# A change to a kernel

A Trainium2 kernel in raw Bass. Each change is traced through the code before it is run; then its result is given, and at the end why.

## The inputs

From the reference program:

~~~python
D_MODEL = 1024
BATCH = 1
SEQ = 256
DEPTH = 1
DEC_BATCH = 8
DEC_SEQ = 1
PAST_LEN = 2048
PAGE_SIZE = 128
GLA_HEADS = 4
GLA_KEY_WIDTH = D_MODEL // 2
GLA_VAL_WIDTH = D_MODEL
GLA_DK = GLA_KEY_WIDTH // GLA_HEADS
GLA_DV = GLA_VAL_WIDTH // GLA_HEADS
GLA_GATE_RANK = 16
GLA_GATE_TAU = 16.0
GLA_CHUNK = 64
RG_WIDTH = D_MODEL
RG_BLOCKS = 8
RG_BLOCK_W = RG_WIDTH // RG_BLOCKS
CONV_W = 4
RG_C = 8.0
N_BRANCH = 2
N_IN = 2 * GLA_KEY_WIDTH + 2 * GLA_VAL_WIDTH + GLA_GATE_RANK + RG_WIDTH + N_BRANCH * D_MODEL
N_EXPERTS = 32
TOP_K = 4
D_EXPERT = D_MODEL
SWIGLU_LIMIT = 7.0
SWIGLU_ALPHA = 1.702
MOE_BLOCK = 128
DEEPNORM_ALPHA = (2.0 * DEPTH) ** 0.25
DEEPNORM_BETA = (8.0 * DEPTH) ** -0.25
LN_EPS = 1e-5
kernel_name = 'gla_rglru_moe_deepnorm_step'
~~~

The reference program's inputs, by name, type and shape:

~~~text
x_prompt: float32 [1, 256, 1024]
x_sample: float32 [8, 1, 1024]
state_gla: float32 [1, 8, 4, 128, 256]
state_rglru: float32 [1, 8, 1024]
state_conv: float32 [1, 8, 3, 1024]
ln1_g: float32 [1, 1024]
ln1_b: float32 [1, 1024]
w_in: float32 [1, 1024, 6160]
gla_w_a2: float32 [1, 16, 512]
gla_b_a: float32 [1, 512]
gla_norm_g: float32 [1, 1024]
rg_conv_w: float32 [1, 4, 1024]
rg_conv_b: float32 [1, 1024]
rg_w_a: float32 [1, 8, 128, 128]
rg_b_a: float32 [1, 1024]
rg_w_x: float32 [1, 8, 128, 128]
rg_b_x: float32 [1, 1024]
rg_lambda: float32 [1, 1024]
b_merge: float32 [1, 2048]
w_branch: float32 [1, 2, 1024, 1024]
w_o: float32 [1, 1024, 1024]
ln2_g: float32 [1, 1024]
ln2_b: float32 [1, 1024]
router_w: float32 [1, 1024, 32]
router_b: float32 [1, 32]
moe_w_gu: float32 [1, 32, 1024, 2048]
moe_b_gu: float32 [1, 32, 2048]
moe_w_down: float32 [1, 32, 1024, 1024]
moe_b_down: float32 [1, 32, 1024]
~~~

## The kernel

This version passes the check below. Parts that the changes do not touch are left out, as marked.

~~~python
from contextlib import ExitStack
import concourse.bass as bass
from concourse import mybir
F32 = mybir.dt.float32
BF16 = mybir.dt.bfloat16
I32 = mybir.dt.int32
ALU = mybir.AluOpType
ACT = mybir.ActivationFunctionType
AX_X = mybir.AxisListType.X
P = 128
D = 1024
NB = D // P
SEQ, DEC = 256, 8
T = SEQ + DEC
H, DK, DV = 4, 128, 256
CH = 64
NCH = SEQ // CH
RANK = 16
CW = 4
CIN = CW - 1 + SEQ + DEC * CW
COUT = CIN - (CW - 1)
E = 32
CAP = 64
PAIRS = E // 2
PASSES = -(-T // CAP)
F = D
ALPHA = 2.0 ** 0.25
EPS = 1e-5
LIMIT, SWISH = 7.0, 1.702
TILES = [(0, P), (P, P), (2 * P, DEC)]
NT = len(TILES)
FAR = 4096.0
WCOL = 256
SLOT = NB * T
PACK = {}
# ... lines 36 to 41 left out
NPACK = _at
OUT_CONVP, OUT_CONVS, OUT_HP, OUT_HS = 0, 24, 24 + 192, 24 + 192 + 8
NOUT = OUT_HS + NB * DEC
# ... lines 45 to 58 left out
def build(nc, xT, w_in, w_branch, w_o, gla_w_a2, rg_w_a, rg_w_x, state_gla, pack, b_gu, ln1_g, ln1_b, ln2_g, ln2_b,
# ... lines 60 to 67 left out
    def add_tiles(name, matrix, col, blocks):
        for b in range(0, blocks, 2):
            tiles.append((name, b, matrix, col + b * P))
    add_tiles("xr", w_in[0], xr0, NB)
# ... lines 72 to 76 left out
    add_tiles("b1", w_branch[0, 1], 0, NB)
    add_tiles("b0", w_branch[0, 0], 0, NB)
    add_tiles("wo", w_o[0], 0, NB)
    tile_of = {f"{n}{b + j}": (i, j) for i, (n, b, _, _) in enumerate(tiles) for j in range(2)}
    with ExitStack() as ctx:
        def sb(name, shape, dt=F32):
            return ctx.enter_context(nc.sbuf_tensor(name, shape, dt))
        def ps(name, shape):
            return ctx.enter_context(nc.psum_tensor(name, shape, F32))
        def sem(name):
            return ctx.enter_context(nc.semaphore(name))
        gu_w = sb("gu_w", [P, NB, 2 * F])
        dn_w = sb("dn_w", [P, NB, D])
        ring = dn_w[:, :, :].rearrange("p (s a) n -> p s (a n)", a=2).rearrange("p s (k n) -> p s k n", n=WCOL)
        gate_w = gu_w[:, 7, :].rearrange("p (w n d) -> p w n d", w=2, n=NB)
        dstate = [gu_w[:, 5 + i // 2, (i % 2) * D:(i % 2 + 1) * D] for i in range(4)]
        x_in = sb("x_in", [P, NB, T])
        arena = sb("arena", [P, 10 * SLOT])
        def slot(i, first=0, size=SLOT):
            return arena[:, i * SLOT + first:i * SLOT + first + size]
        def blocks(ap, n):
            return ap.rearrange("p (n t) -> p n t", n=n)
        HALF = H * T
        cin = blocks(slot(0, 0, NB * CIN), NB)
        xc = blocks(slot(2), NB)
        rgate = blocks(slot(3), NB)
        igate = blocks(slot(4), NB)
        decay = blocks(slot(5), NB)
        root = blocks(slot(6), NB)
        ctmp = slot(6, 0, 2 * COUT).rearrange("p (a n) -> p a n", a=2)
# ... lines 107 to 135 left out
        HF = F // 2
# ... lines 137 to 147 left out
        b3 = slot(1, 1024, F).bitcast(BF16)[0:3 * E, :]
        braw = gu_w[0:3 * E, 4, :]
        y2 = slot(0, 0, NT * D).rearrange("p (t n) -> p t n", t=NT)
        consts = sb("consts", [P, NPACK])
        def con(name):
            a, w = PACK[name]
            return consts[:, a:a + w]
# ... lines 155 to 157 left out
        before = sb("before", [P, P])
# ... lines 159 to 162 left out
        low_w = sb("low_w", [P, NB, RANK])
# ... lines 164 to 194 left out
        NRX = (PASSES + 1) * E
# ... lines 196 to 205 left out
        GATE, UP, DOWN, ACTT = (pool4[:, i, :] for i in range(4))
        GATH, SCAT, SCAT2 = ub, ob, ub
        last_bank = [ub[:, 0, :], ub[:, 1, :], ob[:, 1, :], pool4[:, 2, :], pool4[:, 3, :], ob[:, 0, :]]
        tile_in = [sem(f"tile_in{i}") for i in range(4)]
        filled = [sem(f"filled{i}") for i in range(4)]
        drained = [sem(f"drained{i}") for i in range(4)]
        x_landed, pack_in, low_in, a2_in, gate_in = (sem(n) for n in ("x_landed", "pack_in", "low_in", "a2_in", "gate_in"))
        ln_in, ln2_in, rb_in, bdn_in = (sem(n) for n in ("ln_in", "ln2_in", "rb_in", "bdn_in"))
        dst_in = [sem(f"dst_in{i}") for i in range(4)]
        dst_out = [sem(f"dst_out{i}") for i in range(4)]
# ... lines 216 to 232 left out
        braw_in, b3_step, oh_ready = sem("braw_in"), sem("b3_step"), sem("oh_ready")
# ... lines 234 to 245 left out
        def bank(name):
            return pool4[:, job[name] % 4, :]
        def open_job(eng, name):
            i = job[name]
            if i >= 4:
                eng.wait_ge(drained[i % 4], i // 4)
        def wait_filled(eng, name):
            eng.wait_ge(filled[job[name] % 4], job[name] // 4 + 1)
        def wait_drained(eng, name):
            eng.wait_ge(drained[job[name] % 4], job[name] // 4 + 1)
        fl = lambda name: filled[job[name] % 4]
        dr = lambda name: drained[job[name] % 4]
        class Steps:
            def __init__(self, eng, s):
                self.eng, self.s, self.n, self.base = eng, s, 0, 0
            def done(self, ins):
                ins.then_inc(self.s, 1)
                self.n += 1
            def settle(self):
                self.eng.wait_ge(self.s, self.base + self.n)
        def moe_loops(eng, body):
            with eng.Fori(0, PAIRS) as pair:
                body(pair, pair)
            eng.wait_ge(flag_done, 1)
            over = eng.value_load(flag[0:1, 0:1], min_val=0, max_val=1)
            with eng.If(over == 1):
                with eng.Fori(1, PASSES) as turn:
                    with eng.Fori(0, PAIRS) as pair:
                        body(turn * PAIRS + pair, pair)
        block = ctx.enter_context(nc.Block())
        @block.sync
        def _(sp):
            sp.dma_start(x_in[:, :, :], xT).then_inc(x_landed, 16)
            for i, (name, b, matrix, col) in enumerate(tiles):
                if i >= 4:
                    former = tiles[i - 4]
                    wait_filled(sp, f"{former[0]}{former[1] + 1}")
                sp.dma_start(ring[:, i % 4, :, :],
                             matrix[:, col:col + WCOL].rearrange("(k p) n -> p k n", p=P)).then_inc(tile_in[i % 4], 16)
                if i == 0:
                    sp.dma_start(consts[:, :], pack).then_inc(pack_in, 16)
                    sp.dma_start(low_w[:, :, :], w_in[0, :, low0:low0 + RANK].rearrange("(k p) n -> p k n", p=P)
                                 ).then_inc(low_in, 16)
                    sp.dma_start(a2[:, :], gla_w_a2[0]).then_inc(a2_in, 16)
                if i == 2:
                    for part in range(3):
                        sp.dma_start(braw[part * E:(part + 1) * E, :], b_gu[0]).then_inc(braw_in, 16)
                if i == 1:
                    sp.dma_start(gate_w[:, 0, :, :], rg_w_a[0].rearrange("n c d -> c n d")).then_inc(gate_in, 16)
                    sp.dma_start(gate_w[:, 1, :, :], rg_w_x[0].rearrange("n c d -> c n d")).then_inc(gate_in, 16)
            sp.wait_ge(b3_step, 9)
            for i in range(4):
                sp.wait_ge(dst_out[i], 32)
            def body(it, pair):
                for j in range(2):
                    n = it * 2 + j
                    for k in range(NB):
                        sp.wait_ge(gu_used, n * NB + k + 1)
                        sp.dma_start(gu_w[:, k, :], w_gu[0, bass.ds(pair * 2 + j, 1), k * P:(k + 1) * P, :]
                                     .rearrange("e p n -> (e p) n")).then_inc(gu_in[k], 16)
                    for k in range(NB):
                        sp.wait_ge(dn_used, n * NB + k + 1)
                        sp.dma_start(dn_w[:, k, :], w_down[0, bass.ds(pair * 2 + j, 1), k * P:(k + 1) * P, :]
                                     .rearrange("e p n -> (e p) n")).then_inc(dn_in[k], 16)
            moe_loops(sp, body)
            for t, (first, rows) in enumerate(TILES):
                sp.wait_ge(y2_done, t + 1)
                dst = y_prompt[0, first:first + rows, :] if t < 2 else y_sample.rearrange("b s d -> (b s) d")
                sp.dma_start(dst, y2[0:rows, t, :]).then_inc(stored, 16)
            sp.wait_ge(stored, 16 * NT)
        @block.gpsimd
        def _(pool):
# ... lines 318 to 336 left out
            for part in range(3):
                pool.wait_ge(pool_c, 10 + part)
                g.iota(which[part * E:(part + 1) * E, :], pattern=[[0, CAP]], base=0, channel_multiplier=1,
                       allow_small_or_imprecise_dtypes=True).then_inc(pool_c, 1)
            pool.wait_ge(pool_c, 13)
            g.iota(eid[:, 0:E], pattern=[[1, E]], base=0, channel_multiplier=0,
                   allow_small_or_imprecise_dtypes=True).then_inc(pool_c, 1)
            pool.wait_ge(pool_c, 14)
            g.memset(eid[:, E:E + 1], 0.0).then_inc(pool_c, 1)
            pool.wait_ge(braw_in, 48)
            n = 0
            for part in range(3):
                r = slice(part * E, (part + 1) * E)
                if n:
                    pool.wait_ge(b3_step, n)
                for _ in range(part):
                    g.tensor_copy(b3[r, :], braw[r, :]).then_inc(b3_step, 1)
                    pool.wait_ge(b3_step, n + 1)
                    g.tensor_tensor(braw[r, :], braw[r, :], b3[r, :], ALU.subtract).then_inc(b3_step, 1)
                    n += 2
                    pool.wait_ge(b3_step, n)
                g.tensor_copy(b3[r, :], braw[r, :]).then_inc(b3_step, 1)
                n += 1
            pool.wait_ge(b3_step, n)
            pool.wait_ge(pool_c, 15)
            for b in range(DEC):
                i = b % 4
                if b >= 4:
                    pool.wait_ge(d_done, b - 3)
                    pool.wait_ge(od_full, b - 3)
                    pool.dma_start(gla_sample[0, b - 4].rearrange("h p v -> p h v"),
                                   dstate[i].rearrange("p (h v) -> p h v", h=H)).then_inc(dst_out[i], 16)
                    pool.wait_ge(dst_out[i], 16)
                pool.dma_start(dstate[i].rearrange("p (h v) -> p h v", h=H),
                               state_gla[0, b].rearrange("h p v -> p h v")).then_inc(dst_in[i], 16)
                if b == 3:
                    pool.dma_start(rb[:, :], router_b.partition_broadcast(P).rearrange("p a e -> p (a e)")).then_inc(rb_in, 16)
            for b in range(4, DEC):
                pool.wait_ge(d_done, b + 1)
                pool.wait_ge(od_full, b + 1)
                pool.dma_start(gla_sample[0, b].rearrange("h p v -> p h v"),
# ... lines 378 to 401 left out
            for i, t in enumerate((2, 0, 1)):
                rows = TILES[t][1]
                y = rest[t][0:rows, :]
                if t == 2:
                    pool.wait_ge(xp_hi, 2)
                    g.tensor_tensor(y, x1[0:rows, t, :], xparts[t][0][0:rows, :], ALU.subtract).then_inc(xp_r1_small, 1)
                else:
                    pool.wait_ge(xp_r2, i)
                pool.wait_ge(xp_mid, i + 1)
                g.tensor_tensor(y, y, xparts[t][1][0:rows, :], ALU.subtract).then_inc(xp_r2, 1)
            for i in range(4):
                pool.wait_ge(dst_out[i], 32)
        @block.tensor
        def _(pe):
            mm = nc.tensor.matmul
            def project(name, rhs):
                i, half = tile_of[name]
                pe.wait_ge(tile_in[i % 4], 16 * (i // 4 + 1))
                open_job(pe, name)
                for k in range(NB):
                    last = mm(bank(name)[:, 0:T], ring[:, i % 4, k, half * P:(half + 1) * P], rhs[:, k, :],
                              start=(k == 0), stop=(k == NB - 1))
                last.then_inc(fl(name), 1)
            def turn(name, pieces):
                open_job(pe, name)
                for out, in_ in pieces:
                    rows = in_.shape[0]
                    last = nc.tensor.transpose(out, in_, ident[0:rows, 0:rows])
                last.then_inc(fl(name), 1)
            pe.wait_ge(x_landed, 16)
            for n in range(NB):
                project(f"xr{n}", x_in)
            open_job(pe, "low")
            pe.wait_ge(low_in, 16)
            for k in range(NB):
                last = mm(bank("low")[0:RANK, 0:T], low_w[:, k, :], x_in[:, k, :], start=(k == 0), stop=(k == NB - 1))
            last.then_inc(fl("low"), 1)
            for n in range(H):
                project(f"k{n}", x_in)
            pe.wait_ge(gate_in, 32)
            for n in range(NB):
                pe.wait_ge(conv_done, n + 1)
                for w, name in enumerate((f"r{n}", f"i{n}")):
                    open_job(pe, name)
                    mm(bank(name)[:, 0:T], gate_w[:, w, n, :], xc[:, n, :], start=True, stop=True).then_inc(fl(name), 1)
            for n in range(H):
                project(f"q{n}", x_in)
            for n in range(NB):
                project(f"v{n}", x_in)
            wait_drained(pe, "low")
            pe.wait_ge(a2_in, 16)
            for h in range(H):
                open_job(pe, f"z{h}")
                mm(bank(f"z{h}")[:, 0:T], a2[:, h * DK:(h + 1) * DK], lowT[:, :], start=True, stop=True
                   ).then_inc(fl(f"z{h}"), 1)
            for n in range(NB):
                project(f"g{n}", x_in)
            pe.wait_ge(pool_c, 10)
            for n in range(NB):
                wait_drained(pe, f"v{n}")
# ... lines 462 to 471 left out
            for c in range(NCH):
                p0, cols = (c % 2) * CH, slice(c * CH, (c + 1) * CH)
                for h in range(H):
                    g = 2 * h + c // 2
                    last = mm(bank("sc")[p0:p0 + CH, g * CH:(g + 1) * CH], ke[:, h, cols], qe[:, h, cols],
                              start=True, stop=True)
            last.then_inc(fl("sc"), 1)
            def chunk(c):
                t, p0, cols = c // 2, (c % 2) * CH, slice(c * CH, (c + 1) * CH)
                rows = slice(p0, p0 + CH)
                if c == 2:
                    pe.wait_ge(o_read, 1)
                for h in range(H):
                    out = ob[rows, h // 2, (h % 2) * DV:(h % 2 + 1) * DV]
                    if c:
                        pe.wait_ge(s_done, (c - 1) * H + h + 1)
                    last = mm(out, scs[rows, 2 * h + t, :], vtok[rows, t, h * DV:(h + 1) * DV],
                              start=True, stop=(c == 0))
                    if c:
                        last = mm(out, qe[:, h, cols], Sg[:, h, :], start=False, stop=True)
                last.then_inc(o_full, 1)
                for h in range(H):
                    if c and h % 2 == 0:
                        pe.wait_ge(s_done, (c - 1) * H + h + 2)
                    last = mm(ub[:, h // 2, (h % 2) * DV:(h % 2 + 1) * DV], kdt[rows, t, h * DK:(h + 1) * DK],
                              vtok[rows, t, h * DV:(h + 1) * DV], start=True, stop=True)
                    if h % 2:
                        last.then_inc(u_full, 1)
            for name in [f"vt{t}{s}" for t in range(NT) for s in range(2)] + [f"kt{t}" for t in range(NT)] + ["sc"]:
                wait_drained(pe, name)
            for c in range(NCH):
                chunk(c)
                project(f"m{2 * c}", x_in)
                project(f"m{2 * c + 1}", x_in)
            pe.wait_ge(o_read, 2)
            for b in range(DEC):
                pe.wait_ge(km_done, b + 1)
# ... lines 509 to 512 left out
                    last = mm(ub[:, h // 2, (h % 2) * DV:(h % 2 + 1) * DV], km[:, b % 2, h * DK:(h + 1) * DK],
                              vtok[0:DEC, 2, h * DV:(h + 1) * DV], start=True, stop=True)
                last.then_inc(d_full, 1)
                project(f"m{NB + b}", x_in)
                pe.wait_ge(d_done, b + 1)
                for n in range(NB):
                    h, col = n // 2, (n % 2) * P
# ... lines 520 to 556 left out
            def logits(k):
                wait_drained(pe, f"xt{k}")
                return mm(ob[0:E, 0, 0:T], router_w[:, k, :], x1T[:, k, :], start=(k == 0), stop=(k == NB - 1))
# ... lines 560 to 580 left out
            def gather():
                for n in range(NB):
                    for t in range(NT):
                        for part in range(3):
                            last = mm(GATH[:, n // 4, n % 4 * P:(n % 4 + 1) * P], xparts[t][part][:, n * P:(n + 1) * P],
                                      pick[:, t, :], start=(t == 0 and part == 0), stop=(t == NT - 1 and part == 2))
                last.then_inc(gath_done, 1)
            def turn_weights(done):
                for t, (first, rows) in enumerate(TILES):
                    last = nc.tensor.transpose(SCAT[:, 0, first:first + rows], wpick[0:rows, t, :],
                                               ident[0:rows, 0:rows])
                last.then_inc(done, 1)
# ... lines 593 to 597 left out
            def body(it, pair):
                for j in range(2):
                    n = it * 2 + j
                    if j == 0:
                        pe.wait_ge(xg_ready, it + 1)
                    pe.wait_ge(gu_read, n + 1)
                    pe.wait_ge(oh_ready, n + 1)
                    quarters = [((GATE, UP)[f // 2][f % 2 * CAP:(f % 2 + 1) * CAP, :], slice(f * HF, (f + 1) * HF))
                                for f in range(4)]
                    for out, cols in quarters:
                        mm(out, oh[:, :], b3[:, cols], start=True, stop=False)
                    for k in range(NB):
                        pe.wait_ge(gu_in[k], n * 16 + 16)
                        for out, cols in quarters:
                            last = mm(out, xg[:, k, j * CAP:(j + 1) * CAP], gu_w[:, k, cols],
                                      start=False, stop=(k == NB - 1))
                        last.then_inc(gu_used, 1)
                    if j == 0:
                        pe.wait_ge(wpicked, it + 1)
                        pe.wait_ge(scat_read, it * 5 + 1)
                        turn_weights(scat_done)
                        pe.wait_ge(eo_ready, n + 1)
                        for d in range(4):
                            pe.wait_ge(scat_read, it * 5 + 2 + max(d - 1, 0))
                            for x in range(2):
                                last = mm((SCAT, SCAT2)[d % 2][:, x, 0:T], eo[:, (2 * d + x) * P:(2 * d + x + 1) * P],
                                          swT, start=True, stop=True)
                            last.then_inc(scat_done, 1)
                    else:
                        pe.wait_ge(picked, it + 2)
                        pe.wait_ge(scat_read, it * 5 + 6)
                        gather()
                    pe.wait_ge(act_ready, n + 1)
                    for c in range(4):
                        last = nc.tensor.transpose(ACTT[:, c * P:(c + 1) * P], act_s[:, c * P:(c + 1) * P], ident[:, :])
                    last.then_inc(act_tr, 1)
                    pe.wait_ge(actt_ready, n + 1)
                    pe.wait_ge(eo_ready, n + 1)
                    for k in range(NB):
                        pe.wait_ge(dn_in[k], n * 16 + 16)
                        for s in range(2):
                            last = mm(DOWN[s * CAP:(s + 1) * CAP, :], act_t[:, k % 4, k // 4 * CAP:(k // 4 + 1) * CAP],
                                      dn_w[:, k, s * HF:(s + 1) * HF], start=(k == 0), stop=(k == NB - 1))
                        last.then_inc(dn_used, 1)
# ... lines 642 to 661 left out
        def _(sc):
            me = Steps(sc, act)
            a = nc.scalar.activation
            sc.wait_ge(pack_in, 16)
            me.done(a(sp_[:, 0, :], con("lam"), ACT.Abs))
            me.settle()
            me.done(a(sp_[:, 0, :], sp_[:, 0, :], ACT.Exp, scale=-1.0))
            me.settle()
            a(sp_[:, 1, :], sp_[:, 0, :], ACT.Ln, bias=1.0).then_inc(z_ln, 1)
            for n in range(NB):
                wait_filled(sc, f"xr{n}")
                nc.scalar.copy(cin[:, n, CW - 1:CW - 1 + SEQ], bank(f"xr{n}")[:, 0:SEQ])
                nc.scalar.copy(cin[:, n, 2 * (CW - 1) + SEQ:CIN:CW], bank(f"xr{n}")[:, SEQ:T]).then_inc(dr(f"xr{n}"), 1)
            wait_filled(sc, "low")
            nc.scalar.copy(lowT[:, :], bank("low")[0:RANK, 0:T]).then_inc(dr("low"), 1)
            for h in range(H):
                wait_filled(sc, f"k{h}")
                nc.scalar.copy(kT[:, h, :], bank(f"k{h}")[:, 0:T]).then_inc(dr(f"k{h}"), 1)
            for n in range(NB):
                for name, dst, bias in ((f"r{n}", rgate, "b_r"), (f"i{n}", igate, "b_i")):
                    wait_filled(sc, name)
                    a(dst[:, n, :], bank(name)[:, 0:T], ACT.Sigmoid, bias=con(bias)[:, n:n + 1]).then_inc(dr(name), 1)
            for h in range(H):
                wait_filled(sc, f"q{h}")
                nc.scalar.mul(qT[:, h, :], bank(f"q{h}")[:, 0:T], DK ** -0.5).then_inc(dr(f"q{h}"), 1)
            sc.wait_ge(z_min, 1)
            for n in range(NB):
                wait_drained(sc, f"r{n}")
            for n in range(NB):
# ... lines 691 to 693 left out
            for n in range(4):
                wait_filled(sc, f"v{n}")
                nc.scalar.copy(vT[:, n, :], bank(f"v{n}")[:, 0:T]).then_inc(dr(f"v{n}"), 1)
            sc.wait_ge(rg_root, 1)
            a(root, root, ACT.Sqrt).then_inc(rg_rooted, 1)
            for n in range(4, NB):
                wait_filled(sc, f"v{n}")
                nc.scalar.copy(vT[:, n, :], bank(f"v{n}")[:, 0:T]).then_inc(dr(f"v{n}"), 1)
            sc.wait_ge(rg_done, 2)
            for h in range(H):
                wait_filled(sc, f"z{h}")
                a(zb[:, h, :], bank(f"z{h}")[:, 0:T], ACT.Abs, bias=con("b_a")[:, h:h + 1]).then_inc(z_abs, 1)
# ... lines 706 to 714 left out
            for n in range(NB):
                wait_filled(sc, f"g{n}")
                a(gT[:, n, :], bank(f"g{n}")[:, 0:T], ACT.Sigmoid).then_inc(gsig, 1)
            for t, (first, rows) in enumerate(TILES):
                for s in range(2):
                    name = f"vt{t}{s}"
                    wait_filled(sc, name)
                    nc.scalar.copy(vtok[0:rows, t, s * 512:(s + 1) * 512], bank(name)[0:rows, :]).then_inc(dr(name), 1)
            def merge_gate(n):
                wait_filled(sc, f"m{n}")
                dst = mgla[:, n, :] if n < NB else mrg[:, n - NB, :]
                a(dst, bank(f"m{n}")[:, 0:T], ACT.Sigmoid, bias=con("b_merge")[:, n:n + 1]).then_inc(dr(f"m{n}"), 1)
            sc.wait_ge(gla_in, 5)
            for name in ("kt0", "kt1", "kt2"):
                wait_filled(sc, name)
            for c in range(NCH):
                if c % 2 == 1:
                    sc.wait_ge(o_full, c + 1)
                    nc.scalar.copy(otok[:, c // 2, :], ob[:, :, :].rearrange("p a n -> p (a n)")).then_inc(o_read, 1)
                merge_gate(2 * c)
                merge_gate(2 * c + 1)
            for b in range(DEC):
                merge_gate(NB + b)
            sc.wait_ge(od_full, DEC)
            nc.scalar.copy(odT[:, :, :].rearrange("p n b -> p (n b)"), ob[:, 0, 0:NB * DEC]).then_inc(od_sb, 1)
            sc.wait_ge(o_var, 1)
            a(rs[:, 0, 0:2 * H], rs[:, 0, 0:2 * H], ACT.Sqrt).then_inc(o_std, 1)
            for s in range(2):
                wait_filled(sc, f"od{s}")
                nc.scalar.copy(otok[0:DEC, 2, s * 512:(s + 1) * 512], bank(f"od{s}")[0:DEC, :]).then_inc(dr(f"od{s}"), 1)
            sc.wait_ge(o_var, 2)
            a(rs[0:DEC, 0, 2 * H:3 * H], rs[0:DEC, 0, 2 * H:3 * H], ACT.Sqrt).then_inc(o_std, 1)
# ... lines 747 to 755 left out
            def x1_hi(t):
                rows = TILES[t][1]
                if t == 2:
                    sc.wait_ge(x1_small, 2)
                    sc.wait_ge(xp_zero, 3)
                else:
                    sc.wait_ge(x1_done, t + 1)
                nc.scalar.copy(xparts[t][0][0:rows, :], x1[0:rows, t, :]).then_inc(xp_hi, 1)
            def x1_mid(t):
                rows = TILES[t][1]
                if t == 2:
                    sc.wait_ge(xp_r1_small, 1)
                else:
                    sc.wait_ge(xp_r1, t + 1)
                nc.scalar.copy(xparts[t][1][0:rows, :], rest[t][0:rows, :]).then_inc(xp_mid, 1)
# ... lines 771 to 791 left out
            def body(it, pair):
                for j in range(2):
                    n = it * 2 + j
                    sc.wait_ge(gclip, n + 1)
                    a(sbuf_, gbuf, ACT.Sigmoid, scale=SWISH).then_inc(sig_done, 1)
                    sc.wait_ge(act_tr, n + 1)
                    nc.scalar.copy(act_t, ACTT.rearrange("p (c s) -> p c s", c=4)).then_inc(actt_ready, 1)
                    if j == 1:
                        sc.wait_ge(gath_done, it + 2)
                        nc.scalar.copy(xg, GATH[:, :, :].rearrange("p a n -> p (a n)").rearrange("p (n c) -> p n c", n=NB)
                                       ).then_inc(xg_ready, 1)
                    sc.wait_ge(dn_used, n * NB + 2 * NB)
                    sc.wait_ge(scat_done, it * 5 + 5)
                    for s in range(2):
                        last = nc.scalar.copy(eo[j * CAP:(j + 1) * CAP, s * HF:(s + 1) * HF],
                                              DOWN[s * CAP:(s + 1) * CAP, :])
                    last.then_inc(eo_ready, 1)
            moe_loops(sc, body)
            nc.scalar.copy(rs[0:1, 0, 1:2], ident[0:1, 0:1]).then_inc(eo_last, 1)
            for t, (first, rows) in enumerate(TILES):
                sc.wait_ge(y2_var, t + 1)
                a(rs1[0:rows, 0, t:t + 1], rs1[0:rows, 0, t:t + 1], ACT.Sqrt).then_inc(y2_std, 1)
        @block.vector
        def _(v):
            me = Steps(v, dve)
            V = nc.vector
            stt, tt, ts = V.scalar_tensor_tensor, V.tensor_tensor, V.tensor_scalar
            me.done(V.memset(cin[:, :, 0:CW - 1], 0.0))
            v.wait_ge(pack_in, 16)
            me.done(V.tensor_copy(cin[:, :, CW - 1 + SEQ:CIN].rearrange("p n (b f) -> p n b f", f=CW)[:, :, :, 0:CW - 1],
                                  con("conv0").rearrange("p (n b f) -> p n b f", n=NB, b=DEC)))
# ... lines 823 to 830 left out
            for n in range(NB):
                wait_drained(v, f"xr{n}")
                w = lambda j: conv_w[:, n, j:j + 1]
                tmp = ctmp[:, 0, :]
# ... lines 835 to 920 left out
            def k_row(b):
                ts(km[:, b % 2, :], kdt[0:DEC, 2, :], ident[0:DEC, b:b + 1], None, ALU.mult).then_inc(km_done, 1)
# ... lines 923 to 964 left out
            def normalise(t):
                rows = TILES[t][1]
                for h in range(H):
                    o = otok[0:rows, t, h * DV:(h + 1) * DV]
                    last = ts(o, o, mv[0:rows, t, h, 0:1], rs[0:rows, 1, t * H + h:t * H + h + 1], ALU.subtract, ALU.mult)
                last.then_inc(o_norm, 1)
# ... lines 971 to 991 left out
            for n in range(NB):
                wait_drained(v, f"m{n}")
                wait_drained(v, f"b1{n}")
            for n in range(NB):
                wait_filled(v, f"b0{n}")
                me.done(tt(mgla[:, n, :], bank(f"b0{n}")[:, 0:T], mgla[:, n, :], ALU.mult))
                me.settle()
                tt(merged[:, n, :], merged[:, n, :], mgla[:, n, :], ALU.add).then_inc(dr(f"b0{n}"), 1)
            v.wait_ge(x_landed, 16)
            for n in range(NB):
                wait_filled(v, f"wo{n}")
                stt(yT[:, n, :], x_in[:, n, :], ALPHA, bank(f"wo{n}")[:, 0:T], ALU.mult, ALU.add).then_inc(dr(f"wo{n}"), 1)
                if n in (1, 3):
                    V.memset(xparts[2][n // 2], 0.0).then_inc(xp_zero, 1)
# ... lines 1006 to 1067 left out
            v.wait_ge(sel_done, 4)
            tt(ex[:, :, :], lg[:, :, :], mx[:, :, 0:1].to_broadcast([P, NT, E]), ALU.subtract).then_inc(lg_done, 1)
            me.done(ts(eq[:, :, :], sel[:, :, :], -FAR, FAR, ALU.mult, ALU.add))
            me.settle()
# ... lines 1072 to 1076 left out
            def choose(first):
                tt(pick.rearrange("p t (j c) -> p t j c", j=2), iota4,
                   rankx[:, :, first].unsqueeze(3).to_broadcast([P, NT, 2, CAP]), ALU.is_equal).then_inc(picked, 1)
# ... lines 1080 to 1083 left out
            v.wait_ge(pool_c, 15)
            def one_hot(first):
                ts(oh[:, :], which[:, :], eid[:, first], None, ALU.is_equal).then_inc(oh_ready, 1)
            v.wait_ge(b3_step, 9)
            one_hot(slice(0, 1))
            v.wait_ge(ex_done, 1)
            me.done(tt(ex[:, :, :], ex[:, :, :], sel[:, :, :], ALU.mult))
# ... lines 1091 to 1106 left out
            def body(it, pair):
                me.n, me.base = 0, it * STEP + base
                for j in range(2):
                    n = it * 2 + j
                    e = pair * 2 + j
                    v.wait_ge(gu_used, n * NB + 2 * NB)
                    ts(gbuf, GATE, LIMIT, None, ALU.min).then_inc(gclip, 1)
                    ts(ubuf, UP, LIMIT, -LIMIT, ALU.min, ALU.max).then_inc(gu_read, 1)
                    one_hot(bass.ds(e + 1, 1))
                    if j == 0:
                        v.wait_ge(scat_done, it * 5 + 1)
                        V.tensor_copy(swT, SCAT[:, 0, 0:T]).then_inc(scat_read, 1)
                    v.wait_ge(gclip, n + 1)
                    v.wait_ge(gu_read, n + 2)
                    me.done(stt(tbuf, ubuf, 1.0, gbuf, ALU.add, ALU.mult))
                    me.settle()
                    v.wait_ge(sig_done, n + 1)
                    tt(act_s, tbuf, sbuf_, ALU.mult).then_inc(act_ready, 1)
                    if j == 0:
                        v.wait_ge(scat_read, it * 5 + 2)
                        for d in range(4):
                            v.wait_ge(scat_done, it * 5 + 2 + d)
                            y = yacc[:, 2 * d:2 * d + 2, :]
                            tt(y, y, (SCAT, SCAT2)[d % 2][:, :, 0:T], ALU.add).then_inc(scat_read, 1)
                        tt(wpick.rearrange("p t (j c) -> p t j c", j=2), pick.rearrange("p t (j c) -> p t j c", j=2),
                           wtx[:, :, bass.ds(pair * 2, 2)].unsqueeze(3).to_broadcast([P, NT, 2, CAP]), ALU.mult
                           ).then_inc(wpicked, 1)
                        v.wait_ge(wpicked, it + 2)
                        v.wait_ge(gath_done, it + 1)
                        choose(bass.ds(it * 2 + 2, 2))
                assert me.n == STEP, me.n
            STEP = 2
# ... lines 1139 to 1158 left out
            def finish(t):
                rows = TILES[t][1]
                y = y2[0:rows, t, :]
                me.done(stt(y, y, mv1[0:rows, t, 0:1], ln2[0:rows, 0, :], ALU.subtract, ALU.mult))
                v.wait_ge(y2_std, t + 1)
                me.done(V.reciprocal(rs1[0:rows, 1, t:t + 1], rs1[0:rows, 0, t:t + 1]))
                me.settle()
                stt(y, y, rs1[0:rows, 1, t:t + 1], ln2[0:rows, 1, :], ALU.mult, ALU.add).then_inc(y2_done, 1)
# ... lines 1167 to 1181 left out
_NAMES = ("xT", "w_in", "w_branch", "w_o", "gla_w_a2", "rg_w_a", "rg_w_x", "state_gla", "pack", "moe_b_gu", "ln1_g", "ln1_b",
          "ln2_g", "ln2_b", "router_b", "moe_w_gu", "moe_w_down", "moe_b_down")
_OUTS = (("y_prompt", (1, SEQ, D)), ("y_sample", (DEC, 1, D)), ("gla_prompt", (1, 1, H, DK, DV)),
         ("gla_sample", (1, DEC, H, DK, DV)), ("small", (P, NOUT)))
def kernel(**inputs):
# ... lines 1187 to 1190 left out
    def channels(a):
        a = np.moveaxis(a, -1, 0)
        a = a.reshape((-1, P) + a.shape[1:])
        return np.moveaxis(a, 1, 0)
# ... lines 1195 to 1208 left out
    for name in _NAMES:
        a = np.ascontiguousarray(x[name])
        arrays[f"in_{name}"] = a
        args.append(nc.dram_tensor(f"in_{name}", a.shape, mybir.dt.from_np(a.dtype), kind="ExternalInput").ap())
    for name, shape in _OUTS:
        args.append(nc.dram_tensor(f"out_{name}", shape, F32, kind="ExternalOutput").ap())
# ... lines 1215 to 1217 left out
    def rows(a, inner):
        a = a.reshape((P, NB) + inner)
        return np.moveaxis(a, (1, 0), (-2, -1)).reshape(inner + (D,))
# ... lines 1221 to 1227 left out
~~~

## The check

Each version is built for the chip and then run in the instruction-level simulator with its race detector on. The run must end, and the outputs must be finite and agree with the reference within bounds. A version can fail by a data race, a semaphore race, a deadlock, NaN or inf, wrong values, a read of memory that it has not written, or a refusal by the build. The simulator fills memory that was never written with NaN and refuses most reads of bytes that still belong to an earlier tile.

## Change 1, to the kernel above

~~~diff
--- before.py
+++ after.py
@@ -3,6 +3,7 @@
 from concourse import mybir
 F32 = mybir.dt.float32
 BF16 = mybir.dt.bfloat16
+F32R = mybir.dt.float32r
 I32 = mybir.dt.int32
 ALU = mybir.AluOpType
 ACT = mybir.ActivationFunctionType
@@ -20,6 +21,7 @@
 CIN = CW - 1 + SEQ + DEC * CW
 COUT = CIN - (CW - 1)
 E = 32
+SPLITS = 3
 CAP = 64
 PAIRS = E // 2
 PASSES = -(-T // CAP)
@@ -78,6 +80,9 @@
     add_tiles("b0", w_branch[0, 0], 0, NB)
     add_tiles("wo", w_o[0], 0, NB)
     tile_of = {f"{n}{b + j}": (i, j) for i, (n, b, _, _) in enumerate(tiles) for j in range(2)}
+    split_jobs = [f"{n}{b}" for n, m in (("xr", NB), ("k", H), ("q", H), ("v", NB), ("g", NB), ("m", 2 * NB)) for b in range(m)]
+    NSPLIT = len(split_jobs)
+    split_of = {n: p for p, n in enumerate(split_jobs)}
     with ExitStack() as ctx:
         def sb(name, shape, dt=F32):
             return ctx.enter_context(nc.sbuf_tensor(name, shape, dt))
@@ -85,12 +90,20 @@
             return ctx.enter_context(nc.psum_tensor(name, shape, F32))
         def sem(name):
             return ctx.enter_context(nc.semaphore(name))
+        gu_at = nc.sbuf_base
         gu_w = sb("gu_w", [P, NB, 2 * F])
         dn_w = sb("dn_w", [P, NB, D])
         ring = dn_w[:, :, :].rearrange("p (s a) n -> p s (a n)", a=2).rearrange("p s (k n) -> p s k n", n=WCOL)
         gate_w = gu_w[:, 7, :].rearrange("p (w n d) -> p w n d", w=2, n=NB)
         dstate = [gu_w[:, 5 + i // 2, (i % 2) * D:(i % 2 + 1) * D] for i in range(4)]
         x_in = sb("x_in", [P, NB, T])
+        WB = NB * P
+        xh = nc.alloc_sbuf_tensor_at("xh", [P, NB, T], F32R, offset=gu_at + 4 * (NB * 2 * F + NB * D))
+        wh = [nc.alloc_sbuf_tensor_at(f"wh{i}", [P, NB, P], F32R, offset=gu_at + 8 * i * WB) for i in range(SPLITS)]
+        wl = [nc.alloc_sbuf_tensor_at(f"wl{i}", [P, NB, P], F32R, offset=gu_at + 8 * i * WB + 4 * WB) for i in range(SPLITS)]
+        xl_most = nc.alloc_sbuf_tensor_at("xl_most", [P, NB - 1, T], F32R, offset=gu_at + 8 * SPLITS * WB)
+        xl_rest = sb("xl_rest", [P, T], F32R)
+        xl = [xl_most[:, k, :] for k in range(NB - 1)] + [xl_rest[:, :]]
         arena = sb("arena", [P, 10 * SLOT])
         def slot(i, first=0, size=SLOT):
             return arena[:, i * SLOT + first:i * SLOT + first + size]
@@ -100,6 +113,7 @@
         cin = blocks(slot(0, 0, NB * CIN), NB)
         xc = blocks(slot(2), NB)
         rgate = blocks(slot(3), NB)
+        x_raw = blocks(slot(4), NB)
         igate = blocks(slot(4), NB)
         decay = blocks(slot(5), NB)
         root = blocks(slot(6), NB)
@@ -209,6 +223,8 @@
         tile_in = [sem(f"tile_in{i}") for i in range(4)]
         filled = [sem(f"filled{i}") for i in range(4)]
         drained = [sem(f"drained{i}") for i in range(4)]
+        x_hi, x_lo, w_hi, w_lo_first, w_lo = (sem(n) for n in ("x_hi", "x_lo", "w_hi", "w_lo_first", "w_lo"))
+        x_again = sem("x_again")
         x_landed, pack_in, low_in, a2_in, gate_in = (sem(n) for n in ("x_landed", "pack_in", "low_in", "a2_in", "gate_in"))
         ln_in, ln2_in, rb_in, bdn_in = (sem(n) for n in ("ln_in", "ln2_in", "rb_in", "bdn_in"))
         dst_in = [sem(f"dst_in{i}") for i in range(4)]
@@ -255,6 +271,12 @@
             eng.wait_ge(drained[job[name] % 4], job[name] // 4 + 1)
         fl = lambda name: filled[job[name] % 4]
         dr = lambda name: drained[job[name] % 4]
+        def raw_block(p):
+            i, half = tile_of[split_jobs[p]]
+            return ring[:, i % 4, :, half * P:(half + 1) * P]
+        def wait_raw(eng, p):
+            i = tile_of[split_jobs[p]][0]
+            eng.wait_ge(tile_in[i % 4], 16 * (i // 4 + 1))
         class Steps:
             def __init__(self, eng, s):
                 self.eng, self.s, self.n, self.base = eng, s, 0, 0
@@ -275,7 +297,7 @@
         block = ctx.enter_context(nc.Block())
         @block.sync
         def _(sp):
-            sp.dma_start(x_in[:, :, :], xT).then_inc(x_landed, 16)
+            sp.dma_start(x_raw, xT).then_inc(x_landed, 16)
             for i, (name, b, matrix, col) in enumerate(tiles):
                 if i >= 4:
                     former = tiles[i - 4]
@@ -287,13 +309,16 @@
                     sp.dma_start(low_w[:, :, :], w_in[0, :, low0:low0 + RANK].rearrange("(k p) n -> p k n", p=P)
                                  ).then_inc(low_in, 16)
                     sp.dma_start(a2[:, :], gla_w_a2[0]).then_inc(a2_in, 16)
+                if name == "b1" and b == NB - 2:
+                    wait_filled(sp, f"m{2 * NB - 1}")
+                    sp.dma_start(x_in[:, :, :], xT).then_inc(x_again, 16)
                 if i == 2:
                     for part in range(3):
                         sp.dma_start(braw[part * E:(part + 1) * E, :], b_gu[0]).then_inc(braw_in, 16)
                 if i == 1:
                     sp.dma_start(gate_w[:, 0, :, :], rg_w_a[0].rearrange("n c d -> c n d")).then_inc(gate_in, 16)
                     sp.dma_start(gate_w[:, 1, :, :], rg_w_x[0].rearrange("n c d -> c n d")).then_inc(gate_in, 16)
-            sp.wait_ge(b3_step, 9)
+            sp.wait_ge(b3_step, 5)
             for i in range(4):
                 sp.wait_ge(dst_out[i], 32)
             def body(it, pair):
@@ -343,22 +368,32 @@
                    allow_small_or_imprecise_dtypes=True).then_inc(pool_c, 1)
             pool.wait_ge(pool_c, 14)
             g.memset(eid[:, E:E + 1], 0.0).then_inc(pool_c, 1)
+            def low_part(p):
+                pool.wait_ge(w_hi, p + 1)
+                if p > 2:
+                    pool.wait_ge(w_lo, p - 2)
+                g.tensor_tensor(wl[p % SPLITS][:, :, :], raw_block(p), wh[p % SPLITS][:, :, :], ALU.subtract
+                                ).then_inc(w_lo, 1)
+            BIASED = 15
+            for p in range(2, BIASED):
+                low_part(p)
+            pool.wait_ge(w_lo, BIASED - 2)
             pool.wait_ge(braw_in, 48)
-            n = 0
-            for part in range(3):
-                r = slice(part * E, (part + 1) * E)
-                if n:
-                    pool.wait_ge(b3_step, n)
-                for _ in range(part):
-                    g.tensor_copy(b3[r, :], braw[r, :]).then_inc(b3_step, 1)
-                    pool.wait_ge(b3_step, n + 1)
+            def bias_part(part):
+                r = slice(part * E, 3 * E)
+                if part:
                     g.tensor_tensor(braw[r, :], braw[r, :], b3[r, :], ALU.subtract).then_inc(b3_step, 1)
-                    n += 2
-                    pool.wait_ge(b3_step, n)
+                    pool.wait_ge(b3_step, 2 * part)
                 g.tensor_copy(b3[r, :], braw[r, :]).then_inc(b3_step, 1)
-                n += 1
-            pool.wait_ge(b3_step, n)
+                pool.wait_ge(b3_step, 2 * part + 1)
             pool.wait_ge(pool_c, 15)
+            bias_part(0)
+            for p in range(BIASED, NSPLIT - NB - 4):
+                low_part(p)
+                if p == NSPLIT - 2 * NB + 2:
+                    pool.wait_ge(w_lo, p - 1)
+                    bias_part(1)
+                    bias_part(2)
             for b in range(DEC):
                 i = b % 4
                 if b >= 4:
@@ -366,11 +401,14 @@
                     pool.wait_ge(od_full, b - 3)
                     pool.dma_start(gla_sample[0, b - 4].rearrange("h p v -> p h v"),
                                    dstate[i].rearrange("p (h v) -> p h v", h=H)).then_inc(dst_out[i], 16)
+                    low_part(NSPLIT - NB + b)
                     pool.wait_ge(dst_out[i], 16)
                 pool.dma_start(dstate[i].rearrange("p (h v) -> p h v", h=H),
                                state_gla[0, b].rearrange("h p v -> p h v")).then_inc(dst_in[i], 16)
                 if b == 3:
                     pool.dma_start(rb[:, :], router_b.partition_broadcast(P).rearrange("p a e -> p (a e)")).then_inc(rb_in, 16)
+                    for p in range(NSPLIT - NB - 4, NSPLIT - NB + 4):
+                        low_part(p)
             for b in range(4, DEC):
                 pool.wait_ge(d_done, b + 1)
                 pool.wait_ge(od_full, b + 1)
@@ -422,22 +460,35 @@
                     last = mm(bank(name)[:, 0:T], ring[:, i % 4, k, half * P:(half + 1) * P], rhs[:, k, :],
                               start=(k == 0), stop=(k == NB - 1))
                 last.then_inc(fl(name), 1)
+            def project_x(name):
+                p = split_of[name]
+                pe.wait_ge(w_hi, p + 1)
+                pe.wait_ge(*((w_lo_first, p + 1) if p < 2 else (w_lo, p - 1)))
+                open_job(pe, name)
+                h, l = wh[p % SPLITS], wl[p % SPLITS]
+                for k in range(NB):
+                    if p == 0:
+                        pe.wait_ge(x_lo, k + 1)
+                    for w, x in ((h, xh[:, k, :]), (h, xl[k]), (l, xh[:, k, :])):
+                        last = mm(bank(name)[:, 0:T], w[:, k, :], x, start=(k == 0 and w is h and x is not xl[k]),
+                                  stop=(k == NB - 1 and w is l))
+                last.then_inc(fl(name), 1)
             def turn(name, pieces):
                 open_job(pe, name)
                 for out, in_ in pieces:
                     rows = in_.shape[0]
                     last = nc.tensor.transpose(out, in_, ident[0:rows, 0:rows])
                 last.then_inc(fl(name), 1)
+            for n in range(NB):
+                project_x(f"xr{n}")
             pe.wait_ge(x_landed, 16)
-            for n in range(NB):
-                project(f"xr{n}", x_in)
             open_job(pe, "low")
             pe.wait_ge(low_in, 16)
             for k in range(NB):
-                last = mm(bank("low")[0:RANK, 0:T], low_w[:, k, :], x_in[:, k, :], start=(k == 0), stop=(k == NB - 1))
+                last = mm(bank("low")[0:RANK, 0:T], low_w[:, k, :], x_raw[:, k, :], start=(k == 0), stop=(k == NB - 1))
             last.then_inc(fl("low"), 1)
             for n in range(H):
-                project(f"k{n}", x_in)
+                project_x(f"k{n}")
             pe.wait_ge(gate_in, 32)
             for n in range(NB):
                 pe.wait_ge(conv_done, n + 1)
@@ -445,9 +496,9 @@
                     open_job(pe, name)
                     mm(bank(name)[:, 0:T], gate_w[:, w, n, :], xc[:, n, :], start=True, stop=True).then_inc(fl(name), 1)
             for n in range(H):
-                project(f"q{n}", x_in)
-            for n in range(NB):
-                project(f"v{n}", x_in)
+                project_x(f"q{n}")
+            for n in range(NB):
+                project_x(f"v{n}")
             wait_drained(pe, "low")
             pe.wait_ge(a2_in, 16)
             for h in range(H):
@@ -455,7 +506,7 @@
                 mm(bank(f"z{h}")[:, 0:T], a2[:, h * DK:(h + 1) * DK], lowT[:, :], start=True, stop=True
                    ).then_inc(fl(f"z{h}"), 1)
             for n in range(NB):
-                project(f"g{n}", x_in)
+                project_x(f"g{n}")
             pe.wait_ge(pool_c, 10)
             for n in range(NB):
                 wait_drained(pe, f"v{n}")
@@ -501,8 +552,8 @@
                 wait_drained(pe, name)
             for c in range(NCH):
                 chunk(c)
-                project(f"m{2 * c}", x_in)
-                project(f"m{2 * c + 1}", x_in)
+                project_x(f"m{2 * c}")
+                project_x(f"m{2 * c + 1}")
             pe.wait_ge(o_read, 2)
             for b in range(DEC):
                 pe.wait_ge(km_done, b + 1)
@@ -513,7 +564,7 @@
                     last = mm(ub[:, h // 2, (h % 2) * DV:(h % 2 + 1) * DV], km[:, b % 2, h * DK:(h + 1) * DK],
                               vtok[0:DEC, 2, h * DV:(h + 1) * DV], start=True, stop=True)
                 last.then_inc(d_full, 1)
-                project(f"m{NB + b}", x_in)
+                project_x(f"m{NB + b}")
                 pe.wait_ge(d_done, b + 1)
                 for n in range(NB):
                     h, col = n // 2, (n % 2) * P
@@ -662,6 +713,20 @@
         def _(sc):
             me = Steps(sc, act)
             a = nc.scalar.activation
+            def high_part(p):
+                if p >= NSPLIT:
+                    return
+                if p >= SPLITS:
+                    wait_filled(sc, split_jobs[p - SPLITS])
+                wait_raw(sc, p)
+                nc.scalar.copy(wh[p % SPLITS][:, :, :], raw_block(p)).then_inc(w_hi, 1)
+            def after(name):
+                high_part(split_of[name] + SPLITS)
+            sc.wait_ge(x_landed, 16)
+            for k in range(NB):
+                nc.scalar.copy(xh[:, k, :], x_raw[:, k, :]).then_inc(x_hi, 1)
+            for p in range(SPLITS):
+                high_part(p)
             sc.wait_ge(pack_in, 16)
             me.done(a(sp_[:, 0, :], con("lam"), ACT.Abs))
             me.settle()
@@ -672,11 +737,13 @@
                 wait_filled(sc, f"xr{n}")
                 nc.scalar.copy(cin[:, n, CW - 1:CW - 1 + SEQ], bank(f"xr{n}")[:, 0:SEQ])
                 nc.scalar.copy(cin[:, n, 2 * (CW - 1) + SEQ:CIN:CW], bank(f"xr{n}")[:, SEQ:T]).then_inc(dr(f"xr{n}"), 1)
+                after(f"xr{n}")
             wait_filled(sc, "low")
             nc.scalar.copy(lowT[:, :], bank("low")[0:RANK, 0:T]).then_inc(dr("low"), 1)
             for h in range(H):
                 wait_filled(sc, f"k{h}")
                 nc.scalar.copy(kT[:, h, :], bank(f"k{h}")[:, 0:T]).then_inc(dr(f"k{h}"), 1)
+                after(f"k{h}")
             for n in range(NB):
                 for name, dst, bias in ((f"r{n}", rgate, "b_r"), (f"i{n}", igate, "b_i")):
                     wait_filled(sc, name)
@@ -684,6 +751,7 @@
             for h in range(H):
                 wait_filled(sc, f"q{h}")
                 nc.scalar.mul(qT[:, h, :], bank(f"q{h}")[:, 0:T], DK ** -0.5).then_inc(dr(f"q{h}"), 1)
+                after(f"q{h}")
             sc.wait_ge(z_min, 1)
             for n in range(NB):
                 wait_drained(sc, f"r{n}")
@@ -694,11 +762,13 @@
             for n in range(4):
                 wait_filled(sc, f"v{n}")
                 nc.scalar.copy(vT[:, n, :], bank(f"v{n}")[:, 0:T]).then_inc(dr(f"v{n}"), 1)
+                after(f"v{n}")
             sc.wait_ge(rg_root, 1)
             a(root, root, ACT.Sqrt).then_inc(rg_rooted, 1)
             for n in range(4, NB):
                 wait_filled(sc, f"v{n}")
                 nc.scalar.copy(vT[:, n, :], bank(f"v{n}")[:, 0:T]).then_inc(dr(f"v{n}"), 1)
+                after(f"v{n}")
             sc.wait_ge(rg_done, 2)
             for h in range(H):
                 wait_filled(sc, f"z{h}")
@@ -715,6 +785,7 @@
             for n in range(NB):
                 wait_filled(sc, f"g{n}")
                 a(gT[:, n, :], bank(f"g{n}")[:, 0:T], ACT.Sigmoid).then_inc(gsig, 1)
+                after(f"g{n}")
             for t, (first, rows) in enumerate(TILES):
                 for s in range(2):
                     name = f"vt{t}{s}"
@@ -724,6 +795,7 @@
                 wait_filled(sc, f"m{n}")
                 dst = mgla[:, n, :] if n < NB else mrg[:, n - NB, :]
                 a(dst, bank(f"m{n}")[:, 0:T], ACT.Sigmoid, bias=con("b_merge")[:, n:n + 1]).then_inc(dr(f"m{n}"), 1)
+                after(f"m{n}")
             sc.wait_ge(gla_in, 5)
             for name in ("kt0", "kt1", "kt2"):
                 wait_filled(sc, name)
@@ -816,6 +888,12 @@
             me = Steps(v, dve)
             V = nc.vector
             stt, tt, ts = V.scalar_tensor_tensor, V.tensor_tensor, V.tensor_scalar
+            for k in range(NB):
+                v.wait_ge(x_hi, k + 1)
+                tt(xl[k], x_raw[:, k, :], xh[:, k, :], ALU.subtract).then_inc(x_lo, 1)
+            for p in range(2):
+                v.wait_ge(w_hi, p + 1)
+                tt(wl[p][:, :, :], raw_block(p), wh[p][:, :, :], ALU.subtract).then_inc(w_lo_first, 1)
             me.done(V.memset(cin[:, :, 0:CW - 1], 0.0))
             v.wait_ge(pack_in, 16)
             me.done(V.tensor_copy(cin[:, :, CW - 1 + SEQ:CIN].rearrange("p n (b f) -> p n b f", f=CW)[:, :, :, 0:CW - 1],
@@ -997,7 +1075,7 @@
                 me.done(tt(mgla[:, n, :], bank(f"b0{n}")[:, 0:T], mgla[:, n, :], ALU.mult))
                 me.settle()
                 tt(merged[:, n, :], merged[:, n, :], mgla[:, n, :], ALU.add).then_inc(dr(f"b0{n}"), 1)
-            v.wait_ge(x_landed, 16)
+            v.wait_ge(x_again, 16)
             for n in range(NB):
                 wait_filled(v, f"wo{n}")
                 stt(yT[:, n, :], x_in[:, n, :], ALPHA, bank(f"wo{n}")[:, 0:T], ALU.mult, ALU.add).then_inc(dr(f"wo{n}"), 1)
@@ -1084,7 +1162,7 @@
             v.wait_ge(pool_c, 15)
             def one_hot(first):
                 ts(oh[:, :], which[:, :], eid[:, first], None, ALU.is_equal).then_inc(oh_ready, 1)
-            v.wait_ge(b3_step, 9)
+            v.wait_ge(b3_step, 5)
             one_hot(slice(0, 1))
             v.wait_ge(ex_done, 1)
             me.done(tt(ex[:, :, :], ex[:, :, :], sel[:, :, :], ALU.mult))
~~~

### Trace

1. The diff, hunk by hunk.
   - Constants: `F32R`, `SPLITS = 3`. `split_jobs` has 8+4+4+8+8+16 = 48 names, so `NSPLIT` = 48.
   - SBUF: `xh` over `x_in`; `wh`, `wl` and `xl_most` over `gu_w`; new `xl_rest`. `x_raw` is arena slot 4, shared with `igate`.
   - Semaphores: `x_hi, x_lo, w_hi, w_lo_first, w_lo, x_again`. Helpers `raw_block` and `wait_raw`.
   - sync: the first load goes to `x_raw`, a second load goes to `x_in` at tile b1/6, and the `b3_step` wait becomes 5.
   - gpsimd: `low_part`, `bias_part`, and their placement around the `dstate` loop.
   - tensor: `project_x` replaces `project(..., x_in)`; `low` reads `x_raw`.
   - scalar: `high_part` and `after`. vector: `xl`, the first two `wl`, waits on `x_again` and `b3_step` 5.

2. Addresses. `gu_w` takes 8·2048·4 = 65536 bytes and `dn_w` 32768, so `x_in` is expected at `gu_at`+98304, which is the `xh` offset. `WB` = 1024 elements, 4096 bytes. The `wh`/`wl` pairs lie at 0, 8192 and 16384, ending at 24576. `xl_most` takes 7·264·4 = 7392 and ends at 31968. `braw` is row 4, from 32768; `dstate` is rows 5 and 6; `gate_w` is row 7. Nothing overlaps. The only growth is `xl_rest`, 1056 bytes a partition. The full space sum cannot be formed because allocations are left out.

3. Who writes `xh` and `xl` before the first read? ACT waits `x_landed` 16, then copies k = 0..7, each raising `x_hi`. DVE waits `x_hi` k+1, subtracts into `xl[k]` and raises `x_lo`. PE at p = 0 waits `x_lo` k+1, which carries both facts. After k = 7 all eight blocks are covered for later jobs.

4. Can `igate` overwrite `x_raw` too soon? ACT's first `igate` write follows its own `wait_filled` on `low` and on the later `i0`. PE's `low` matmuls read `x_raw` before `low` is filled. DVE's reads raised `x_lo`, which PE waited for before filling xr0. ACT's `xh` copies are also behind that chain. `low` itself waits `x_landed`. Other users of slot 4 in the left-out lines are not seen (partly left out: kernel).

5. Accumulation flags in `project_x`. At k = 0 the term (h, xh) has `start` true. For (h, xl[0]), `x is not xl[k]` is false because the list holds the same object. For (l, xh), `w is h` is false. `stop` is true only on (l, xh) at k = 7. That is one `first_mm` per 264-column group (1056 bytes, inside a 2 KiB bank), as the Trainium skill's PSUM page requires. Only the low·low product is dropped, and the operands are written in their own float32r type.

6. Counts of `w_hi` and `w_lo`. ACT issues p = 0,1,2, then `after(name)` issues p+3: xr0 gives 3, k3 (p = 11) gives 14, m12 (44) gives 47; m13 gives 48, which returns. DVE does 0 and 1 on `w_lo_first`. Pool: 2..14, 15..35, 36..43 at b = 3, 44..47 at b = 4..7. That is every p once. After low p the count is p-1, matching PE's `(w_lo, p - 1)`. The entry wait `p - 2` is the count after the previous part.

7. Reuse of `wh[p%3]` and `wl[p%3]`. ACT before p = 3 waits filled xr0, so PE has finished reading slot 0. Pool before writing `wl[0]` at p = 3 waits `w_hi` 4, which follows that same wait; it also orders DVE's earlier write. At p = 34 the previous user is p = 31, g7, with the same chain. The ring block is safe too: sync reloads it after the second job of the tile is filled, and PE waited for the high and low parts, both of which read the raw block.

8. Does ACT wait for a tile sync cannot load? The visible job order puts p in tile p//2. Tile i needs the jobs of tile i-4, at most p-7, while ACT asks for p only once p-3 is filled. The same holds at p = 47, tile 23, which needs tile 19 (m7).

9. Could the Pool loop close a cycle? At b = 3, low 43 (m11) needs `w_hi` 44, from `after("m8")`. m8 is projected in PE's decode trip 0, before its `d_done` 1 wait, and needs low 40, issued already. PE trips 0 to 3 use the four states already requested. At b = 4, low 44 needs m9 filled, in PE trip 1. Its load for sample 4 then precedes PE's need in trip 4. At b = 7, low 47 needs m12 filled, in PE trip 4; low 44 and that trip's state are earlier on Pool. No cycle appears in the printed lines.

10. Earlier phases. PE q0..q2 (p = 12..14) have high parts from k1..k3; Pool does them before `bias_part(0)`. v0..v2 have theirs from q1..q3, issued before ACT's `z_min` wait. g0..g2 come from v5..v7 before ACT's `rg_done` wait. m0..m2 come from g5..g7 before `gla_in`. Each ACT pause leaves three prepared blocks, and PE's z jobs precede g0 as before. The left-out z lines cannot be checked here.

11. Bias splitting. Part 0 copies rows 0:96, step 1. Part 1 subtracts on 32:96 to 2, waits 2, copies to 3. Part 2 acts on 64:96 to 4 and 5. The three row groups receive the same residuals as the old nine-step form. Both waiters ask for 5. Pool waits each step, so its read after write is ordered. `braw_in` 48 is waited first.

12. Are those operands legal? Part 1 starts at partition 32 and covers 64 partitions, where the old lines took 32 at a time. GpSimd works in SBUF with partitions from dim 0, and both inputs start in one quadrant. The Trainium skill does not say whether 64 partitions may start at 32. This stays an open risk of a build refusal.

13. The second x load. Tile b1/6 is i = 27, if the left-out tile list follows PE's order, and its former tile ends in m15. The explicit `wait_filled` on m15 guarantees it either way: PE's last `xh` read is done, and the ACT writes and DVE reads of `xh` precede it. All m tiles have been issued, so the wait can be met. DVE waits `x_again` 16 before `stt(yT...)` reads `x_in`.

14. Expert loads over `wh`, `wl` and `xl`. Sync reaches its `body` only after the m15 wait, which covers PE's reads and the ACT, DVE and Pool accesses feeding them. Row 4 is behind `b3_step` 5, and rows 5 and 6 behind `dst_out` 32.

15. Weighing. No race, count error or cycle follows from the printed lines. The riskiest new access is the float32r scratch over `gu_w` and `x_in`, closed by `wait_filled(sp, f"m{2 * NB - 1}")` for the reload and by `wait_filled(sc, split_jobs[p - SPLITS])` for the ring of three. What remains is the 64-row operand from partition 32, and the unseen slot users. The forecast is a pass, with a build refusal as the main alternative.

Verdict before the run: it passes the check (chance of passing: 71 in 100).

### Result

The version was refused by the build.

~~~text
AssertionError: SBUF tensor xh_49 offset=114785 not aligned to 32
  line 1293, in kernel: build(nc, *args)
  line 101, in build: xh = nc.alloc_sbuf_tensor_at("xh", [P, NB, T], F32R, offset=gu_at + 4 * (NB * 2 * F + NB * D))
~~~

## Trying a fix

The message refuses `xh` because its offset 114785 is not a multiple of 32. That offset is `gu_at + 4 * (NB * 2 * F + NB * D)`; the added term is 4 * (16384 + 8192) = 98304, a multiple of 32. So `gu_at` was 16481, one byte past a multiple of 32, and the line `gu_at = nc.sbuf_base` that the change adds set off the refusal. The value is read before `gu_w` is allocated, and an allocator that aligns its tensors would likely start `gu_w` at 16512. A repair has to supply that rounded start. Rounding once at `gu_at` also mends `wh`, `wl` and `xl_most`, whose added terms are multiples of 4096. Rounding only the `xh` offset would leave those three misaligned.

~~~diff
--- before.py
+++ after.py
@@ -91,5 +91,5 @@
         def sem(name):
             return ctx.enter_context(nc.semaphore(name))
-        gu_at = nc.sbuf_base
+        gu_at = -(-nc.sbuf_base // 32) * 32
         gu_w = sb("gu_w", [P, NB, 2 * F])
         dn_w = sb("dn_w", [P, NB, D])
~~~

`gu_at` becomes 16512, so `xh` lies at 114816 and the other placed tensors are aligned too. 16512 is also a multiple of 128, so a coarser start alignment up to 128 gives the same address. The sizes of `gu_w` and `dn_w` leave no gap before `x_in`. Two risks remain: that the allocator places `gu_w` elsewhere, and that the build refuses the 64-row Pool operand from partition 32, which the first refusal may have hidden. A pass is more likely. Chance of passing: 72 in 100.

The patched version was refused by the build.

~~~text
AssertionError: TensorTensor input 0 (gu_w) accesses 64 partitions starting at partition 32; an SBUF/PSUM operand of a non-DMA instruction must start at partition 0 (up to 128 partitions), 64 (up to 64) or 32 or 96 (up to 32)
  line 1293, in kernel: build(nc, *args)
  line 341, in build: @block.gpsimd
  line 395, in _: bias_part(1)
  line 385, in bias_part: g.tensor_tensor(braw[r, :], braw[r, :], b3[r, :], ALU.subtract).then_inc(b3_step, 1)
~~~

### A second try, on top of the first

The run shows the first fault gone: the build got past `xh`, and a second fault that it hid now shows. Step 12 had left this one open. In `bias_part(1)`, `r = slice(part * E, 3 * E)` is 32:96, so the subtract takes 64 partitions from partition 32, where at most 32 are allowed. The copy after it has the same slip on `braw` and `b3`. Parts 0 and 2 are legal: 96 rows from partition 0 and 32 from 64. Part 1 therefore needs the groups 32:64 and 64:96 apart. Starting at 0 would subtract from group 0, whose `b3` rows must stay. The steps become 1 + 4 + 2 = 7, so the inner waits and both outer waits for 5 must follow; left at 5, they would pass before part 2.

~~~diff
--- before.py
+++ after.py
@@ -319,5 +319,5 @@
                     sp.dma_start(gate_w[:, 0, :, :], rg_w_a[0].rearrange("n c d -> c n d")).then_inc(gate_in, 16)
                     sp.dma_start(gate_w[:, 1, :, :], rg_w_x[0].rearrange("n c d -> c n d")).then_inc(gate_in, 16)
-            sp.wait_ge(b3_step, 5)
+            sp.wait_ge(b3_step, 7)
             for i in range(4):
                 sp.wait_ge(dst_out[i], 32)
@@ -381,10 +381,13 @@
             pool.wait_ge(braw_in, 48)
             def bias_part(part):
-                r = slice(part * E, 3 * E)
+                groups = [slice(q * E, (q + 1) * E) for q in range(part, 3)] if part else [slice(0, 3 * E)]
+                end = (1, 5, 7)[part]
                 if part:
-                    g.tensor_tensor(braw[r, :], braw[r, :], b3[r, :], ALU.subtract).then_inc(b3_step, 1)
-                    pool.wait_ge(b3_step, 2 * part)
-                g.tensor_copy(b3[r, :], braw[r, :]).then_inc(b3_step, 1)
-                pool.wait_ge(b3_step, 2 * part + 1)
+                    for r in groups:
+                        g.tensor_tensor(braw[r, :], braw[r, :], b3[r, :], ALU.subtract).then_inc(b3_step, 1)
+                    pool.wait_ge(b3_step, end - len(groups))
+                for r in groups:
+                    g.tensor_copy(b3[r, :], braw[r, :]).then_inc(b3_step, 1)
+                pool.wait_ge(b3_step, end)
             pool.wait_ge(pool_c, 15)
             bias_part(0)
@@ -1163,5 +1166,5 @@
             def one_hot(first):
                 ts(oh[:, :], which[:, :], eid[:, first], None, ALU.is_equal).then_inc(oh_ready, 1)
-            v.wait_ge(b3_step, 5)
+            v.wait_ge(b3_step, 7)
             one_hot(slice(0, 1))
             v.wait_ge(ex_done, 1)
~~~

Every bias operand now starts at 0, 32 or 64 with a legal length. Pool waits run 1, 3, 5, 6, 7: each subtract is complete before its copy, and each copy before the next subtract. The two instructions of a group pair touch disjoint rows. The arithmetic is unchanged, and both outer waits ask for the final 7. A left-out waiter on `b3_step` is unlikely. The simulator has not yet run the new float32r scratch or the Pool order, which is the main risk. Chance of passing: 77 in 100.

The patched version passed the check.

The run confirms both repairs together, not on a chip. They cure the faults and keep the change; `bias_part(1)` gives up two 64-row instructions for four 32-row ones. The second try's "whose `b3` rows must stay" and "therefore needs the groups 32:64 and 64:96 apart" are false: `which` repeats in each group and the matmul with `oh` sums all three, so by the printed lines ranges 0:64 and 0:32 would serve, with five steps.

## Why change 1 failed

A tensor placed at a fixed SBUF offset needs an absolute offset that is a multiple of 32, by the first assertion. The overlay must also start where `gu_w` starts, which the rounded base likely gives. Before the change no printed line placed a tensor by hand: `sb` left each address to the allocator.

The second rule is the second assertion's: an SBUF or PSUM operand of a non-DMA instruction may cover up to 128 partitions from partition 0, 64 from 64, and 32 from 32 or 96. Before the change `slice(part * E, (part + 1) * E)` kept each bias operand at 32 rows.

On a chip. The build refuses this version, so no program exists and nothing reaches a chip.

The trace in hindsight. Step 2 went wrong. It said "`x_in` is expected at `gu_at`+98304, which is the `xh` offset" and checked only distances relative to `gu_at`. By the diff, nothing in the kernel rounds `nc.sbuf_base` before four kinds of hand-placed tensor use it. The relative terms are all multiples of 32, so the question rested on the base, which no step examined.

Step 12 named the second fault as an open risk, and the first try's run bore it out. Its own remark that the old lines took 32 rows at a time was the hint. The first assertion had stopped the build before that operand. Step 15 kept a build refusal as its main alternative, for the operand of step 12 and not for the offset. The counts in steps 6 and 11 hold when recounted.

To carry over. When a change places SBUF tensors at fixed offsets from the allocator's current base, check the absolute offset against the builder's alignment of 32, and check that the base equals the rounded start of the tensor to be overlaid. Agreement of the relative distances proves neither. When it widens the partition range of an SBUF or PSUM operand of a non-DMA instruction, check the length against what the start partition allows: from 32, at most 32.
